# A change to a kernel

A Trainium2 kernel in raw Bass. Each change is traced through the code before it is run; then its result is given, and at the end why.

## The inputs

From the reference program:

~~~python
D_MODEL = 1024
BATCH = 1
SEQ = 512
DEPTH = 1
DEC_BATCH = 1
DEC_SEQ = 32
PAST_LEN = 256
CHUNK = 64
N_META = 16
ROPE_THETA = 500000.0
EPS = 1e-6
QBLOCK = 128
A_HEADS = 8
A_NOPE = 64
A_ROPE = 32
A_V = 64
A_QRANK = 256
A_KVRANK = 128
A_SCALE = (A_NOPE + A_ROPE) ** -0.5
B_HEADS = 8
B_HEAD_DIM = 64
B_ROT = B_HEAD_DIM // 4
B_SCALE = B_HEAD_DIM ** -0.5
IDX_HEADS = 8
IDX_DIM = 64
IDX_ROT = IDX_DIM // 4
IDX_TOPK = 256
IDX_W_SCALE = (IDX_HEADS * IDX_DIM) ** -0.5
PEER_HEADS = 8
PEER_DKEY = 128
N_KEYS = 128
N_EXPERTS = N_KEYS * N_KEYS
PEER_TOPK = 16
PEER_BLOCK = 256
IN_SPLITS = (A_QRANK, A_KVRANK, A_ROPE, B_HEADS * B_HEAD_DIM, B_HEAD_DIM, B_HEAD_DIM,
             IDX_HEADS * IDX_DIM, IDX_HEADS, IDX_DIM, D_MODEL, D_MODEL)
IN_COLS = A_QRANK + A_KVRANK + A_ROPE + B_HEADS * B_HEAD_DIM + 2 * B_HEAD_DIM + IDX_HEADS * IDX_DIM + IDX_HEADS + IDX_DIM + 2 * D_MODEL
kernel_name = 'hybrid_mla_dsa_peer_stream_step'
~~~

The reference program's inputs, by name, type and shape:

~~~text
x_prompt: float32 [1, 512, 1024]
x_sample: float32 [1, 32, 1024]
cache_a_latent: float32 [1, 1, 256, 128]
cache_a_kpe: float32 [1, 1, 256, 32]
cache_b_k: float32 [1, 1, 256, 64]
cache_b_v: float32 [1, 1, 256, 64]
cache_b_idx_k: float32 [1, 1, 256, 64]
meta_tokens: float32 [16, 1024]
ln1_g: float32 [1, 1024]
w_in: float32 [1, 1024, 3688]
a_q_norm_g: float32 [1, 256]
a_kv_norm_g: float32 [1, 128]
a_w_uq: float32 [1, 256, 768]
a_w_ukv: float32 [1, 128, 1024]
a_qk_g: float32 [1, 2, 96]
b_qk_g: float32 [1, 2, 64]
w_o_a: float32 [1, 512, 1024]
w_o_b: float32 [1, 512, 1024]
w_out: float32 [1, 1024, 1024]
ln2_g: float32 [1, 1024]
peer_wq: float32 [1, 1024, 1024]
peer_subkeys: float32 [1, 8, 2, 128, 64]
peer_u: float32 [1, 16384, 1024]
peer_v: float32 [1, 16384, 1024]
~~~

## The kernel

This version passes the check below. Parts that the changes do not touch are left out, as marked.

~~~python
import numpy as np
import concourse.bass as bass
from concourse import mybir
F32 = mybir.dt.float32
F32R = mybir.dt.float32r
BF16 = mybir.dt.bfloat16
U32 = mybir.dt.uint32
ALU = mybir.AluOpType
ACT = mybir.ActivationFunctionType
AX_X = mybir.AxisListType.X
P = 128
D = 1024
DC = D // P
SEQ, DEC, META, PAST = 512, 32, 16, 256
TOK = SEQ + DEC + META
NQ = SEQ + DEC
NT = 5
KEYS = META + SEQ + PAST + DEC
KPROMPT = META + SEQ
KCACHE = KPROMPT
KSAMPLE = KPROMPT + PAST
CHUNK = 64
EPS = 1e-6
THETA = 500000.0
H = 8
NOPE, ROPE, AV = 64, 32, 64
AQK = NOPE + ROPE
QRANK, KVRANK = 256, 128
HD = 64
BROT = HD // 4
A_SCALE = AQK ** -0.5
B_SCALE = HD ** -0.5
IDX_SCALE = (H * HD) ** -0.5
TOPK_P = min(256, SEQ // 4)
TOPK_S = min(256, (PAST + DEC) // 4)
C_KV = QRANK
C_KPE = C_KV + KVRANK
C_B = C_KPE + ROPE
NPAIR = H + 1
C_BV = C_B + NPAIR * 2 * HD
C_IW = C_BV + HD
COLS = C_IW + H
PJ = COLS // 4
assert PJ * 4 == COLS and PJ <= 512
NKEY = 128
PH = 8
TOPE = 16
SLOTS = PH * TOPE
HALF = NQ // 2
HIDE = -1e30
NEG = -3.0e38
TAKEN = -3.3e38
SEEN = -3.2e38
GAINS = KVRANK + ROPE + NPAIR * HD + AQK + NOPE
G_KPE = KVRANK
G_B = G_KPE + ROPE
G_Q = G_B + NPAIR * HD
G_KN = G_Q + AQK
TABS = 2 * ROPE + 2 * BROT
def rows_of(t):
    return P if t < 4 else DEC + META
def queries_of(t):
    return P if t < 4 else DEC
def key_columns(t):
    if t < 4:
        return [(0, P, META + P * t)]
    if t == 4:
        return [(0, DEC, KSAMPLE), (DEC, META, 0)]
    return [(0, P, KCACHE + P * (t - 5))]
class Plan:
    def __init__(self, nc, at):
        self.nc, self.at = nc, at
    def __call__(self, name, shape, dt=F32):
        size = int(np.prod(shape[1:])) * (2 if dt == BF16 else 4)
        size = (size + 31) // 32 * 32
        t = self.nc.alloc_sbuf_tensor_at(name, shape, dt, offset=self.at)
        self.at += size
        return t
BASE = 16512
class Chain:
    def __init__(self, eng):
        self.eng, self.n = eng, {}
    def __call__(self, ins, sem):
        ins.then_inc(sem, 1)
        self.n[sem.name] = self.n.get(sem.name, 0) + 1
        self.eng.wait_ge(sem, self.n[sem.name])
def mid(ap, n):
    return ap.unsqueeze(1).to_broadcast([ap.shape[0], n, ap.shape[1]])
def last(ap, n):
    return ap.unsqueeze(2).to_broadcast([ap.shape[0], ap.shape[1], n])
def project(nc, io, m, sem):
# ... lines 92 to 116 left out
    psum = lambda name, shape: nc.psum_tensor(name, shape, F32)
    with psum("ps_x", [P, DC, P]) as ps_x, psum("ps_pj", [P, 2, 512]) as ps_pj, \
            psum("ps_tr", [P, 2, 4, P]) as ps_tr, psum("ps_mm", [P, 2, 512]) as ps_mm, nc.Block() as block:
        s_x = [sem(f"a_x{t}") for t in range(NT)]
        s_win = [sem(f"a_win{c}") for c in range(4)]
# ... lines 122 to 158 left out
        before = {6: 5, 0: 6, 1: 0, 2: 1, 3: 2, 4: 3}
        def pair(buf, g):
            return buf[:, C_B + 2 * HD * g:C_B + 2 * HD * (g + 1)]
        @block.sync
        def _(sp):
            def load_x(t):
                if t < 4:
                    sp.dma_start(x2[t % 2][:, :], io.x_prompt[P * t:P * (t + 1), :]).then_inc(s_x[t], 16)
                else:
                    sp.dma_start(x2[t % 2][0:DEC, :], io.x_sample[:, :]).then_inc(s_x[t], 16)
                    sp.dma_start(x2[t % 2][DEC:DEC + META, :], io.meta_tokens[:, :]).then_inc(s_x[t], 16)
# ... lines 170 to 181 left out
            for t in range(NT):
# ... lines 183 to 186 left out
                buf = pr[t % 2]
                for dst, c0, n in ((0, C_KV, KVRANK), (1, C_KPE, ROPE), (2, C_B + 2 * HD * H, HD),
                                   (3, C_BV, HD), (4, C_B + 2 * HD * H + HD, HD)):
                    if t < 4:
                        sp.dma_start(io.new_p[dst][META + P * t:META + P * (t + 1), :],
                                     buf[:, c0:c0 + n]).then_inc(s_out[t % 2], 16)
                    else:
                        sp.dma_start(io.new_s[dst][:, :], buf[0:DEC, c0:c0 + n]).then_inc(s_out[0], 16)
                        sp.dma_start(io.new_p[dst][0:META, :],
                                     buf[DEC:DEC + META, c0:c0 + n]).then_inc(s_out[0], 16)
            sp.wait_ge(s_out[0], 16 * 5 * 4)
            sp.wait_ge(s_out[1], 16 * 5 * 2)
        @block.gpsimd
        def _(pool):
            nc.gpsimd.memset(ident[:, :], 0.0).then_inc(s_ident, 1)
            pool.wait_ge(s_ident, 1)
            nc.gpsimd.affine_select(out=ident[:, :], in_=ident[:, :], compare_op=ALU.not_equal, fill=1.0,
                                    base=0, pattern=[[-1, P]], channel_multiplier=1).then_inc(s_ident, 1)
        @block.scalar
        def _(act):
            act.dma_start(m.bik[0:HD, KCACHE:KSAMPLE], io.bk_t[:, :]).then_inc(s_cache, 16)
# ... lines 208 to 210 left out
            def root(n_sem, r_sem, n, dst, src):
                act.wait_ge(n_sem, n)
                nc.scalar.activation(dst, src, ACT.Sqrt).then_inc(r_sem, 1)
            def proj_out(t, quarters):
                r = rows_of(t)
                for c in quarters:
                    act.wait_ge(s_proj, 4 * t + c + 1)
                    if c == 0 and t >= 2:
                        act.wait_ge(s_out[t % 2], 16 * 5 * (t // 2))
                        act.wait_ge(s_tr, index[(t - 2, "pair", 2)] + 1)
                    nc.scalar.copy(pr[t % 2][0:r, PJ * c:PJ * (c + 1)],
                                   ps_pj[0:r, c % 2, 0:PJ]).then_inc(s_pr, 1)
            def tr_out(key):
# ... lines 224 to 228 left out
                if kind == "lat":
# ... lines 230 to 233 left out
                    for j in range(2):
                        nc.scalar.activation(cq[:, j, 0:r], bank[:, j, 0:r], ACT.Copy, scale=qg[:, j:j + 1])
                    nc.scalar.copy(lat[:, 0:r], bank[:, 2, 0:r]).then_inc(s_trc, 1)
                    return
                moves = []
                for r0, nr, k0 in key_columns(t):
                    if kind == "pair" and g == 2:
                        moves.append((m.bik[:, k0:k0 + nr], bank[:, 0, r0:r0 + nr]))
                    if kind == "k":
                        moves.append((m.kt[0:AQK, 4 * g:4 * g + 4, k0:k0 + nr], bank[0:AQK, :, r0:r0 + nr]))
                nq = queries_of(t)
                if kind == "pair" and g < 2:
                    moves.append((m.biq[:, 4 * g:4 * g + 4, P * t:P * t + nq], bank[:, :, 0:nq]))
                if kind == "q":
                    moves.append((m.qt[0:AQK, 4 * g:4 * g + 4, P * t:P * t + nq], bank[0:AQK, :, 0:nq]))
                for i, (dst, src) in enumerate(moves):
                    ins = nc.scalar.copy(dst, src)
                ins.then_inc(s_trc, 1)
            def mm_out(t, kind):
                r = rows_of(t) if t < NT else P
                for j in range(2):
                    act.wait_ge(s_mm, mm_index[(t, kind, j)] + 1)
                    if kind == "q":
                        if j == 0 and t:
                            act.wait_ge(s_tr, index[(t - 1, "q", 1)] + 1)
                        nc.scalar.copy(qf[0:r, 4 * j:4 * j + 4, :],
                                       ps_mm[0:r, j, 0:4 * AQK].rearrange("p (h c) -> p h c", h=4)
                                       ).then_inc(s_mmc, 1)
                    else:
                        if j == 0 and t in before:
                            act.wait_ge(s_tr, index[(before[t], "k", 1)] + 1)
                        kv = ps_mm[0:r, j, :].rearrange("p (h c) -> p h c", h=4)
                        nc.scalar.copy(kf[0:r, 4 * j:4 * j + 4, 0:NOPE], kv[:, :, 0:NOPE])
                        nc.scalar.copy(m.va[0:r, t, 4 * j:4 * j + 4, :], kv[:, :, NOPE:]).then_inc(s_mmc, 1)
            def root_latents(t):
                root(s_ms_l, s_rt_l, t + 1, stp[:, 2, 0:2], stp[:, 1, 0:2])
            def root_rows(t):
                lo = 0 if t < NT else 16
                root(s_ms_q, s_rt_q, turn_of[t] + 1, stq[:, 2, lo:24], stq[:, 1, lo:24])
# ... lines 273 to 301 left out
            act.wait_ge(s_cache, 16 * 4)
        @block.vector
        def _(dve):
            step = Chain(dve)
# ... lines 306 to 310 left out
            def x_scale(t):
                r = rows_of(t)
                dve.wait_ge(s_x[t], 16 if t < 4 else 32)
                if t:
                    dve.wait_ge(s_xT, DC * t)
                step(v.tensor_tensor_reduce(out=xs[0:r, :], in0=x2[t % 2][0:r, :], in1=x2[t % 2][0:r, :],
                                            scale=1.0, scalar=0.0, op0=ALU.mult, op1=ALU.add,
                                            accum_out=stx[0:r, 0:1]), s_step)
                v.tensor_scalar(stx[:, 1:2], stx[:, 0:1], 1.0 / D, EPS, ALU.mult, ALU.add).then_inc(s_ms_x, 1)
                dve.wait_ge(s_rt_x, t + 1)
                step(v.reciprocal(stx[:, 3:4], stx[:, 2:3]), s_step)
                step(v.tensor_scalar(xs[0:r, :], x2[t % 2][0:r, :], stx[0:r, 3:4], None, ALU.mult), s_xs)
            def hT_out(t):
                r = rows_of(t)
                for j in range(2):
                    dve.wait_ge(s_xT, DC * t + 4 * (j + 1))
                    v.tensor_tensor(m.ht[:, 4 * j:4 * j + 4, P * t:P * t + r], ps_x[:, 4 * j:4 * j + 4, 0:r],
                                    last(ln1[:, 4 * j:4 * j + 4], r), ALU.mult).then_inc(s_hT, 1)
            def rotate(x, cos, sin, n, half):
                r = x.shape[0]
                a = t1[0:r, 0:2 * n * half].rearrange("p (n k) -> p n k", n=n)
                b = t2[0:r, 0:2 * n * half].rearrange("p (n k) -> p n k", n=n)
                v.tensor_tensor(a, x, mid(cos, n), ALU.mult)
                v.tensor_tensor(b[:, :, 0:half], x[:, :, half:2 * half], mid(sin[:, 0:half], n), ALU.mult)
                step(v.tensor_tensor(b[:, :, half:2 * half], x[:, :, 0:half],
                                     mid(sin[:, half:2 * half], n), ALU.mult), s_step)
                return v.tensor_tensor(x, a, b, ALU.add)
# ... lines 338 to 428 left out
            for t in range(NT):
# ... lines 430 to 434 left out
                if t + 1 < NT:
                    latent_norm(t + 1)
        @block.tensor
        def _(pe):
            def x_transposes(t):
                r = rows_of(t)
                pe.wait_ge(s_xs, t + 1)
                if t:
                    pe.wait_ge(s_hT, 2 * t)
                for c in range(DC):
                    nc.tensor.transpose(ps_x[:, c, 0:r], xs[0:r, P * c:P * (c + 1)],
                                        ident[0:r, 0:r]).then_inc(s_xT, 1)
            def projection(t, quarters=range(4)):
                r = rows_of(t)
                pe.wait_ge(s_hT, 2 * t + 2)
                for c in quarters:
                    if t == 0:
                        pe.wait_ge(s_win[c], 16)
                    if 4 * t + c >= 2:
                        pe.wait_ge(s_pr, 4 * t + c - 1)
                    for k in range(DC):
                        ins = nc.tensor.matmul(ps_pj[0:r, c % 2, 0:PJ], m.ht[:, k, P * t:P * t + r],
                                               w_tok[:, c, k, :], start=(k == 0), stop=(k == DC - 1))
                    ins.then_inc(s_proj, 1)
# ... lines 459 to 518 left out
def attend(nc, io, m, sem):
# ... lines 520 to 539 left out
    N = len(units)
# ... lines 541 to 544 left out
    TURN, VALUES, LAG = 2, 3, 3
# ... lines 546 to 548 left out
    def keys(t):
        return (0, META + P * (t + 1)) if t < 4 else (KPROMPT, PAST + DEC)
    def blocks(t):
        if t < 4:
            return [(META + P * j, P, j) for j in range(t + 1)] + [(0, META, None)]
        return [(0, P, 5), (P, P, 6), (PAST, DEC, 4)]
    def value(kind, h, r, j):
        if kind == "mla":
            return m.va[0:r, j, h, :] if j is not None else vm[0:r, AV * h:AV * (h + 1)]
        return m.vb[0:r, j, :] if j is not None else vm[0:r, H * AV:]
    def halves(buf, t):
        q, nk = queries_of(t), keys(t)[1]
        return buf[0:q, 0:nk].rearrange("p (a k) -> p a k", a=2)
    psum = lambda name, shape: nc.psum_tensor(name, shape, F32)
    with psum("ps_sc", [P, 2, 2, 512]) as ps_sc, psum("ps_pt", [P, 4, P]) as ps_pt, \
            psum("ps_o", [P, 2, 512]) as ps_o, psum("ps_g", [P, 512]) as ps_g, nc.Block() as block:
        s_wg = [sem("b_wg0"), sem("b_wg1")]
        s_gate = sem("b_gate")
# ... lines 567 to 578 left out
        s_o = sem("b_o")
        @block.sync
        def _(sp):
            sp.dma_start(vm[:, 0:H * AV], m.va[DEC:DEC + META, 4, :, :].rearrange("p h c -> p (h c)")).then_inc(s_vm, 16)
            sp.dma_start(vm[:, H * AV:], m.vb[DEC:DEC + META, 4, :]).then_inc(s_vm, 16)
            for i in range(2 * DC):
                if i >= 2:
                    sp.wait_ge(s_gate, 2 * (i - 1))
                sp.dma_start(wg[i % 2][:, :, :], io.w_gate[i, :, :, :]).then_inc(s_wg[i % 2], 16)
        def turned_at(j, r, q):
            return ps_pt[0:r, j, 0:q] if j < 4 else ps_g[0:r, 0:q]
        def wait_consumed(eng, n):
            if n in idx_no:
                eng.wait_ge(s_rel, idx_no[n] + 1)
            else:
                eng.wait_ge(s_logit, att_no[n] + 1)
        @block.tensor
        def _(pe):
            def scores(n):
# ... lines 598 to 612 left out
            def turn(n):
                t, kind, h = units[n]
                q, i = queries_of(t), att_no[n]
                pe.wait_ge(s_prob, i + 1)
                if t == 3 and h == 0:
                    pe.wait_ge(s_gatec, len(gates))
                for j, (c, r, _) in enumerate(blocks(t)):
                    ins = nc.tensor.transpose(turned_at(j, r, q), prob[i % 3][0:q, c:c + r], ident[0:q, 0:q])
                ins.then_inc(s_pt, 1)
            def values(n):
# ... lines 623 to 625 left out
                pe.wait_ge(s_ptc, i + 1)
                if h == 0 and t:
                    pe.wait_ge(s_o, 2 * t - 1 + x)
                if i == 0:
# ... lines 630 to 635 left out
            def gate(g):
                i, hf = gates[g]
                if hf == 0:
                    pe.wait_ge(s_wg[i % 2], 16 * (i // 2 + 1))
                if g:
                    pe.wait_ge(s_gatec, g)
                for k in range(DC):
                    ins = nc.tensor.matmul(ps_g[:, 0:HALF], wg[i % 2][:, k, :], m.ht[:, k, HALF * hf:HALF * (hf + 1)],
                                           start=(k == 0), stop=(k == DC - 1))
                ins.then_inc(s_gate, 1)
            for n in range(N + VALUES):
# ... lines 647 to 652 left out
                if n in gate_at:
                    gate(gate_at[n])
        @block.scalar
        def _(act):
            def unit(n):
# ... lines 658 to 669 left out
                if i >= 3:
                    act.wait_ge(s_pt, i - 2)
                if h == 0 and t >= 2:
                    act.wait_ge(s_o, 2 * (t - 2) + 1 + x)
                nk = keys(t)[1]
                nc.scalar.activation(prob[i % 3][0:q, 0:nk], logit[i % 3][0:q, 0:nk], ACT.Exp,
                                     bias=mx[0:q, i % 3, 1:2], scale=A_SCALE if x == 0 else B_SCALE,
                                     accum_out=total[0:q, t % 2, x, h:h + 1]).then_inc(s_prob, 1)
            def turned(n):
                t, kind, h = units[n]
                q, i = queries_of(t), att_no[n]
                act.wait_ge(s_pt, i + 1)
                if i >= 2:
                    act.wait_ge(s_pv, i - 1)
                bl = blocks(t)
                full = sum(r == P for _, r, _ in bl)
                nc.scalar.copy(probT[i % 2][:, 0:full, 0:q], ps_pt[:, 0:full, 0:q])
                r = bl[-1][1]
                nc.scalar.copy(probT[i % 2][0:r, full, 0:q], turned_at(full, r, q)).then_inc(s_ptc, 1)
            for n in range(N + TURN):
                if n - TURN in att_no:
# ... lines 691 to 693 left out
                if n - 1 in gate_at:
                    g = gate_at[n - 1]
                    i, hf = gates[g]
                    act.wait_ge(s_gate, g + 1)
                    nc.scalar.copy(m.sg[:, i // DC, i % DC, HALF * hf:HALF * (hf + 1)],
                                   ps_g[:, 0:HALF]).then_inc(s_gatec, 1)
        @block.vector
        def _(dve):
            step = Chain(dve)
            v = nc.vector
            def index_unit(n):
                t, _, h = units[n]
                q, nk = queries_of(t), keys(t)[1]
                i = idx_no[n]
                dve.wait_ge(s_rel, i + 1)
                w = m.iw[0:q, t, h:h + 1]
                if h == 0:
                    step(v.tensor_scalar(score[0:q, 0:nk], rel[i % 2][0:q, 0:nk], w, None, ALU.mult), s_acc)
                else:
                    step(v.scalar_tensor_tensor(out=score[0:q, 0:nk], in0=rel[i % 2][0:q, 0:nk], scalar=w,
                                                in1=score[0:q, 0:nk], op0=ALU.mult, op1=ALU.add), s_acc)
            def hide_ahead(t):
                if t < 4:
                    nk = keys(t)[1]
                    step(v.memset(score[0:CHUNK, nk - CHUNK:nk], NEG), s_step)
            def choose_some(t, h):
                q, nk = queries_of(t), keys(t)[1]
                sc = score[0:q, 0:nk]
                rounds = (TOPK_P if t < 4 else TOPK_S) // 8
                assert rounds <= 2 * H
                for _ in range(2 * h, min(2 * h + 2, rounds)):
                    step(v.max(best[0:q, :], sc), s_step)
                    step(v.match_replace(sc, best[0:q, :], sc, TAKEN), s_step)
            def hide_unchosen(t):
                q, nk = queries_of(t), keys(t)[1]
                sc = score[0:q, 0:nk]
                step(v.tensor_scalar(biasB[0:q, 0:nk], sc, SEEN, HIDE, ALU.is_gt, ALU.mult), s_step)
                if t < 4:
                    step(v.tensor_tensor(biasB[0:q, 0:nk], biasB[0:q, 0:nk], biasA[0:q, KPROMPT - nk:], ALU.add),
                         s_step)
            def logits(n):
# ... lines 735 to 746 left out
                step(v.tensor_tensor_reduce(out=halves(logit[i % 3], t), in0=ps_sc[0:q, n % 2, :, 0:nk // 2],
                                            in1=bias, scale=1.0, scalar=NEG, op0=ALU.add, op1=ALU.max,
                                            accum_out=mx[0:q, i % 3, 0:1]), s_logit)
                v.tensor_scalar(mx[0:q, i % 3, 1:2], mx[0:q, i % 3, 0:1],
                                -(A_SCALE if kind == "mla" else B_SCALE), None, ALU.mult).then_inc(s_max, 1)
            def normalise(n):
                t, kind, _ = units[n]
                q, x = queries_of(t), 0 if kind == "mla" else 1
                dve.wait_ge(s_pv, att_no[n] + 1)
                step(v.reciprocal(inv[0:q, :], total[0:q, t % 2, x, :]), s_step)
                step(v.tensor_tensor(m.oab[0:q, t, x, :].rearrange("p (h c) -> p h c", h=H),
                                     ps_o[0:q, x, :].rearrange("p (h c) -> p h c", h=H),
                                     last(inv[0:q, :], AV), ALU.mult), s_o)
            step(v.memset(biasA[:, :], 0.0), s_step)
            step(v.memset(biasA[0:CHUNK, KPROMPT - CHUNK:], HIDE), s_step)
            for n in range(N + LAG):
# ... lines 763 to 774 left out
                k = n - LAG
                if k >= 0 and units[k][1] != "index" and units[k][2] == H - 1:
                    normalise(k)
def merge(nc, io, m, sem):
# ... lines 779 to 794 left out
    assert lo.at <= m.temps
    hrows = m.hrows = Plan(nc, m.temps)("hrows", [P, NT, D])
    m.wq0 = Plan(nc, lo.at)("wq0", [P, DC, P])
    m.after_wq0 = lo.at + DC * P * 4
# ... lines 799 to 801 left out
    with nc.psum_tensor("ps_m", [P, 8, 512], F32) as ps, nc.Block() as block:
# ... lines 803 to 818 left out
        s_h2 = sem("c_h2")
        @block.sync
        def _(sp):
            for x in range(2):
                sp.dma_start(wo[0][:, x, :, :], io.w_o[0, x, :, :, :]).then_inc(s_wo[0], 16)
            for x in range(2):
                sp.dma_start(wo[1][:, x, :, :], io.w_o[1, x, :, :, :]).then_inc(s_wo[1], 16)
            sp.dma_start(m.x[:, 0:4, :], io.x_prompt[:, :].rearrange("(t p) d -> p t d", p=P)).then_inc(s_x, 16)
            sp.dma_start(m.x[0:DEC, 4, :], io.x_sample[:, :]).then_inc(s_x, 16)
            sp.dma_start(ln2[:, :], io.ln2[:, :]).then_inc(s_ln, 16)
            for c in range(2):
                sp.dma_start(w_out[:, c, :, :], io.w_out[c, :, :, :]).then_inc(s_wout[c], 16)
            sp.dma_start(m.wq0[:, :, :], io.peer_wq[0, :, :, :]).then_inc(m.s_wq0, 16)
        @block.tensor
        def _(pe):
            for t in range(NT):
# ... lines 835 to 841 left out
                                                  ident[0:q, 0:q])
                    ins.then_inc(s_ot, 1)
            pe.wait_ge(s_otc, 2 * NT)
            for n in range(2 * DC):
                j, hf = n // 2, n % 2
                b = 2 * (n % 4)
                if n % 8 == 0:
                    pe.wait_ge(s_wo[n // 8], 32)
                if n >= 4:
                    pe.wait_ge(s_mt, n - 3)
                for x in range(2):
                    for k in range(4):
                        ins = nc.tensor.matmul(ps[:, b + x, 0:HALF], wo[j // 4][:, x, k, P * (j % 4):P * (j % 4 + 1)],
                                               ot[:, x, k, HALF * hf:HALF * (hf + 1)], start=(k == 0), stop=(k == 3))
                ins.then_inc(s_z, 1)
            pe.wait_ge(s_mt, 2 * DC)
            def out(t):
                q = queries_of(t)
                for c in range(2):
                    if t == 0:
                        pe.wait_ge(s_wout[c], 16)
                    n = 2 * t + c
                    if n >= 4:
                        pe.wait_ge(s_res, n - 3)
                    for k in range(DC):
                        ins = nc.tensor.matmul(ps[0:q, n % 4, :], mt[:, k, P * t:P * t + q], w_out[:, c, k, :],
                                               start=(k == 0), stop=(k == DC - 1))
                    ins.then_inc(s_y, 1)
            def turn(t):
                q = queries_of(t)
                pe.wait_ge(s_xs, t + 1)
                for c in range(DC):
                    n = 2 * t + c // 4
                    if c % 4 == 0 and n >= 4:
                        pe.wait_ge(s_h2, n - 3)
                    ins = nc.tensor.transpose(ps[:, 4 + n % 4, P * (c % 4):P * (c % 4) + q],
                                              hrows[0:q, t, P * c:P * (c + 1)], ident[0:q, 0:q])
                    if c % 4 == 3:
                        ins.then_inc(s_hT, 1)
            out(0)
            for t in range(NT):
                if t + 1 < NT:
                    out(t + 1)
                turn(t)
        @block.scalar
        def _(act):
            for n in range(2 * NT):
                t, x = n // 2, n % 2
                q = queries_of(t)
                act.wait_ge(s_ot, n + 1)
                nc.scalar.copy(ot[:, x, :, P * t:P * t + q],
                               ps[:, n % 8, :].rearrange("p (c k) -> p c k", c=4)[:, :, 0:q]).then_inc(s_otc, 1)
            for n in range(2 * DC):
                if n >= 2:
                    act.wait_ge(s_mt, n - 1)
                nc.scalar.activation(sg[:, n % 2, :, :], m.sg[:, :, n // 2, HALF * (n % 2):HALF * (n % 2 + 1)],
                                     ACT.Sigmoid).then_inc(s_sig, 1)
            for t in range(NT):
                act.wait_ge(s_ms, t + 1)
                nc.scalar.activation(st[:, 2:3], st[:, 1:2], ACT.Sqrt).then_inc(s_rt, 1)
        @block.vector
        def _(dve):
            step = Chain(dve)
            v = nc.vector
            step(v.memset(st[:, :], 1.0), s_step)
            for n in range(2 * DC):
                j, hf = n // 2, n % 2
                dve.wait_ge(s_sig, n + 1)
                dve.wait_ge(s_z, n + 1)
                step(v.tensor_tensor(part[:, :, :], sg[:, n % 2, :, :], ps[:, 2 * (n % 4):2 * (n % 4) + 2, 0:HALF],
                                     ALU.mult), s_step)
                step(v.tensor_tensor(mt[:, j, HALF * hf:HALF * (hf + 1)], part[:, 0, :], part[:, 1, :], ALU.add),
                     s_mt)
            dve.wait_ge(s_x, 32)
            dve.wait_ge(s_ln, 16)
            def residual(t):
                q = queries_of(t)
                for c in range(2):
                    n = 2 * t + c
                    dve.wait_ge(s_y, n + 1)
                    step(v.tensor_tensor(m.x[0:q, t, 512 * c:512 * (c + 1)], ps[0:q, n % 4, :],
                                         m.x[0:q, t, 512 * c:512 * (c + 1)], ALU.add), s_res)
            def norm(t):
                q = queries_of(t)
                step(v.tensor_tensor_reduce(out=hrows[0:q, t, :], in0=m.x[0:q, t, :], in1=m.x[0:q, t, :], scale=1.0,
                                            scalar=0.0, op0=ALU.mult, op1=ALU.add, accum_out=st[0:q, 0:1]), s_step)
                v.tensor_scalar(st[:, 1:2], st[:, 0:1], 1.0 / D, EPS, ALU.mult, ALU.add).then_inc(s_ms, 1)
                dve.wait_ge(s_rt, t + 1)
                step(v.reciprocal(st[:, 3:4], st[:, 2:3]), s_step)
                step(v.scalar_tensor_tensor(out=hrows[0:q, t, :], in0=m.x[0:q, t, :], scalar=st[0:q, 3:4],
                                            in1=ln2[0:q, :], op0=ALU.mult, op1=ALU.mult), s_xs)
            def columns(t):
                q = queries_of(t)
                for j in range(2):
                    n = 2 * t + j
                    dve.wait_ge(s_hT, n + 1)
                    v.tensor_copy(m.h2t[:, 4 * j:4 * j + 4, P * t:P * t + q],
                                  ps[:, 4 + n % 4, :].rearrange("p (c k) -> p c k", c=4)[:, :, 0:q]
                                  ).then_inc(s_h2, 1)
            for t in range(NT):
                residual(t)
                norm(t)
                if t:
                    columns(t - 1)
            columns(NT - 1)
def queries(nc, io, m, sem):
    m.qh = Plan(nc, m.low)("qh", [P, PH, NQ])
    m.keyb = Plan(nc, m.after_wq0)("keyb", [P, PH, 2, NKEY])
    hi = Plan(nc, m.temps + NT * D * 4)
    wq = [m.wq0] + [hi(f"wq{i}", [P, DC, P]) for i in (1, 2)]
    m.s_key = sem("q_key")
    with nc.psum_tensor("ps_q", [P, 2, 2, 512], F32) as ps, nc.Block() as block:
        s_wq = [m.s_wq0] + [sem(f"q_wq{i}") for i in (1, 2)]
        s_q = sem("q_q")
        s_zero = sem("q_zero")
        s_qc = sem("q_qc")
        @block.sync
        def _(sp):
            for h in range(1, PH):
                if h >= 3:
                    sp.wait_ge(s_q, h - 2)
                sp.dma_start(wq[h % 3][:, :, :], io.peer_wq[h, :, :, :]).then_inc(s_wq[h % 3], 16)
        @block.gpsimd
        def _(pool):
            nc.gpsimd.memset(m.keyb[:, :, :, :], 0.0).then_inc(s_zero, 1)
            pool.wait_ge(s_zero, 1)
            for a in range(2):
                pool.dma_start(m.keyb[HD * a:HD * (a + 1), :, a, :], io.subkeys[a, :, :, :]).then_inc(m.s_key, 16)
        @block.tensor
        def _(pe):
            for h in range(PH):
                pe.wait_ge(s_wq[h % 3], 16 * (h // 3 + 1))
                if h >= 2:
                    pe.wait_ge(s_qc, h - 1)
                for hf in range(2):
                    for k in range(DC):
                        ins = nc.tensor.matmul(ps[:, h % 2, hf, 0:HALF], wq[h % 3][:, k, :],
                                               m.h2t[:, k, HALF * hf:HALF * (hf + 1)],
                                               start=(k == 0), stop=(k == DC - 1))
                ins.then_inc(s_q, 1)
        @block.scalar
        def _(act):
            for h in range(PH):
                act.wait_ge(s_q, h + 1)
                nc.scalar.copy(m.qh[:, h, :].rearrange("p (a k) -> p a k", a=2),
                               ps[:, h % 2, :, 0:HALF]).then_inc(s_qc, 1)
SG = SLOTS // 4
TILE_COLS = [SLOTS] * 4 + [SG]
FIRST = [SLOTS * t for t in range(NT)]
NCOL = sum(TILE_COLS)
BATCH = 8
URING = 8
VRING = 13
LAG = 10
WLAG = 2
DRING = 4
PARTS = 21
assert NCOL % BATCH == 0 and SG % BATCH == 0
def tile_of(c):
    return min(c // SLOTS, NT - 1)
def retrieve(nc, io, m, sem):
    pl = Plan(nc, m.after_x)
    sc = [pl(f"sc{i}", [P, PH, 2, NKEY]) for i in range(2)]
    work = pl("work", [P, NKEY * 2])
    cand = pl("cand", [P, PH, TOPE * TOPE])
    hot = cand[:, :, :].rearrange("p h (i j) -> p (h i) j", i=TOPE)
    top = pl("top", [P, PH, TOPE])
    val = pl("val", [P, PH, 2, TOPE])
    ind = pl("ind", [P, PH, 2, TOPE], U32)
    pos = pl("pos", [P, PH, TOPE], U32)
    posb = pl("posb", [P, 2, SLOTS], U32)
    posf = pl("posf", [P, 2, SLOTS])
    indf = pl("indf", [P, PH, 2, TOPE])
    num = pl("num", [P, TOPE])
    pick = pl("pick", [P, 2, SLOTS])
    ssum = pl("ssum", [P, 2, PH])
    chosen = pl("chosen", [P, NT, 2, SLOTS])
    hsample = pl("hsample", [P, D])
    assert pl.at <= m.after_wq0, pl.at
    pl = Plan(nc, m.after_wq0 + PH * 2 * NKEY * 4)
    diag = pl("diag", [P, DRING, P])
    assert pl.at <= m.temps, pl.at
    pl = Plan(nc, m.temps + NT * D * 4)
    dots = pl("dots", [P, NCOL])
    gel = pl("gel", [P, NCOL])
    weight = pl("weight", [P, NCOL])
    sel = pl("sel", [P, DEC])
    chosen_s = pl("chosen_s", [P, 2, SG])
    urows = [pl(f"urows{i}", [P, D]) for i in range(URING)]
    vrows = [pl(f"vrows{i}", [P, D]) for i in range(VRING)]
    assert pl.at <= m.end, pl.at
    keyb, ident, hrows = m.keyb, m.ident, m.hrows
    def slots_of(t):
        return chosen[:, t, :, :] if t < NT - 1 else chosen_s[:, :, :]
    with nc.psum_tensor("ps_v", [P, 2, 2, 512], F32) as ps_v, \
            nc.psum_tensor("ps_k", [P, 2, 512], F32) as ps_k, nc.Block() as block:
        s_num = sem("d_num")
        s_s = sem("d_s")
        s_sc = sem("d_sc")
        s_used = sem("d_used")
        s_step = sem("d_step")
        s_shift = sem("d_shift")
        s_exp = sem("d_exp")
        s_pick = sem("d_pick")
        s_sel = sem("d_sel")
        s_rows = sem("d_rows")
        s_move = sem("d_move")
        s_u = [sem(f"d_u{i}") for i in range(URING)]
        s_v = [sem(f"d_v{i}") for i in range(VRING)]
        s_dot = sem("d_dot")
        s_gelu = sem("d_gelu")
        s_w = sem("d_w")
        s_diag = sem("d_diag")
        s_pv = sem("d_pv")
        s_y = sem("d_y")
        s_out = sem("d_out")
        @block.sync
        def _(sp):
            for g in range(4):
                sp.dma_start(hsample[DEC * g:DEC * (g + 1), :], hrows[0:DEC, NT - 1, :]).then_inc(s_rows, 16)
            sp.wait_ge(s_pick, NT)
            for g in range(4):
                sp.dma_start(chosen_s[DEC * g:DEC * (g + 1), :, :],
                             chosen[0:DEC, NT - 1, :, SG * g:SG * (g + 1)]).then_inc(s_move, 16)
            for t in range(NT):
                sp.wait_ge(s_y, 2 * t + 2)
                dst = io.y_prompt[P * t:P * (t + 1), :] if t < 4 else io.y_sample[:, :]
                sp.dma_start(dst, m.x[0:queries_of(t), t, :]).then_inc(s_out, 16)
            sp.wait_ge(s_out, 16 * NT)
        @block.gpsimd
        def _(pool):
            nc.gpsimd.iota(num[:, :], [[1, TOPE]], base=0, channel_multiplier=0,
                           allow_small_or_imprecise_dtypes=True).then_inc(s_num, 1)
            def index(c):
                t = tile_of(c)
                k = c - FIRST[t]
                return bass.IndirectOffsetOnAxis(ap=slots_of(t)[:, 0, k:k + 1].bitcast(U32), axis=0)
            for i in range(NCOL + LAG):
                if i < NCOL:
                    t = tile_of(i)
                    if i == FIRST[t]:
                        pool.wait_ge(s_pick, t + 1)
                        if t == NT - 1:
                            pool.wait_ge(s_move, 16 * 4)
                    if i >= URING:
                        pool.wait_ge(s_dot, i - URING + 1)
                    pool.indirect_dma_start(urows[i % URING][:, :], None, io.peer_u[:, :], index(i)
                                            ).then_inc(s_u[i % URING], 16)
                c = i - LAG
                if c >= 0:
                    if c >= VRING:
                        pool.wait_ge(s_pv, c - VRING + 1)
                    pool.indirect_dma_start(vrows[c % VRING][:, :], None, io.peer_v[:, :], index(c)
                                            ).then_inc(s_v[c % VRING], 16)
        @block.tensor
        def _(pe):
            def scores(t):
                q = queries_of(t)
                for g in range(4):
                    n = 4 * t + g
                    if n >= 2:
                        pe.wait_ge(s_sc, n - 1)
                    for i in range(2):
                        ins = nc.tensor.matmul(ps_k[0:q, g % 2, 2 * NKEY * i:2 * NKEY * (i + 1)],
                                               m.qh[:, 2 * g + i, P * t:P * t + q],
                                               keyb[:, 2 * g + i, :, :].rearrange("p a k -> p (a k)"),
                                               start=True, stop=True)
                    ins.then_inc(s_s, 1)
            def mix(c):
                t = tile_of(c)
                k, r = c - FIRST[t], queries_of(t)
                if k == 0 and t >= 2:
                    pe.wait_ge(s_y, 2 * (t - 1))
                pe.wait_ge(s_diag, c + 1)
                pe.wait_ge(s_v[c % VRING], 16 * (c // VRING + 1))
                for j in range(2):
                    ins = nc.tensor.matmul(ps_v[0:r, t % 2, j, :], diag[:, c % DRING, 0:r],
                                           vrows[c % VRING][:, 512 * j:512 * (j + 1)],
                                           start=(k == 0), stop=(k == TILE_COLS[t] - 1))
                ins.then_inc(s_pv, 1)
            pe.wait_ge(m.s_key, 32)
            scores(0)
            scores(1)
            for c in range(NCOL):
                t = tile_of(c)
                if c == FIRST[t] and t + 2 < NT:
                    scores(t + 2)
                mix(c)
        @block.scalar
        def _(act):
            def copy_scores(t):
                q = queries_of(t)
                if t >= 2:
                    act.wait_ge(s_used, t - 1)
                for g in range(4):
                    act.wait_ge(s_s, 4 * t + g + 1)
                    nc.scalar.copy(sc[t % 2][0:q, 2 * g:2 * g + 2, :, :].rearrange("p h a k -> p (h a k)"),
                                   ps_k[0:q, g % 2, :]).then_inc(s_sc, 1)
            def exponentials(t):
                q = queries_of(t)
                act.wait_ge(s_shift, t + 1)
                nc.scalar.activation(top[0:q, :, :], top[0:q, :, :], ACT.Exp).then_inc(s_exp, 1)
            copy_scores(0)
            copy_scores(1)
            exponentials(0)
            for b in range(NCOL // BATCH):
                c0 = BATCH * b
                t = tile_of(c0)
                if c0 == FIRST[t] and t + 2 < NT:
                    copy_scores(t + 2)
                if c0 - FIRST[t] == 12 * BATCH and t + 1 < NT:
                    exponentials(t + 1)
                act.wait_ge(s_dot, c0 + BATCH)
                nc.scalar.activation(gel[:, c0:c0 + BATCH], dots[:, c0:c0 + BATCH],
                                     ACT.Gelu_apprx_tanh).then_inc(s_gelu, 1)
                act.wait_ge(s_w, b + 1)
                if t == NT - 1:
                    act.wait_ge(s_sel, 1)
                r = queries_of(t)
                for c in range(c0, c0 + BATCH):
                    if c >= DRING:
                        act.wait_ge(s_pv, c - DRING + 1)
                    nc.scalar.activation(diag[:, c % DRING, 0:r], (ident if t < NT - 1 else sel)[:, 0:r], ACT.Copy,
                                         scale=weight[:, c:c + 1]).then_inc(s_diag, 1)
        @block.vector
        def _(dve):
            step = Chain(dve)
            v = nc.vector
            def top16(values, where, src, scratch):
                step(v.max(values[:, 0:8], src), s_step)
                v.max_index(where[:, 0:8], values[:, 0:8], src)
                step(v.match_replace(scratch, values[:, 0:8], src, TAKEN), s_step)
                step(v.max(values[:, 8:16], scratch), s_step)
                return v.max_index(where[:, 8:16], values[:, 8:16], scratch)
            def choose(t, part):
                q = queries_of(t)
                if part < PH:
                    if part == 0:
                        dve.wait_ge(s_sc, 4 * t + 4)
                    for a in range(2):
                        ins = top16(val[0:q, part, a, :], ind[0:q, part, a, :], sc[t % 2][0:q, part, a, :],
                                    work[0:q, NKEY * a:NKEY * (a + 1)])
                    step(ins, s_step if part < PH - 1 else s_used)
                elif part == PH:
                    c4 = cand[0:q].rearrange("p h (i j) -> p h i j", i=TOPE)
                    step(v.tensor_tensor(c4, val[0:q, :, 0, :].unsqueeze(3).to_broadcast([q, PH, TOPE, TOPE]),
                                         val[0:q, :, 1, :].unsqueeze(2).to_broadcast([q, PH, TOPE, TOPE]), ALU.add),
                         s_step)
                elif part <= 2 * PH:
                    h = part - PH - 1
                    step(top16(top[0:q, h, :], pos[0:q, h, :], cand[0:q, h, :], work[0:q, :]), s_step)
                elif part == 2 * PH + 1:
                    v.tensor_copy(ssum[0:q, 0, :], top[0:q, :, 0])
                    step(v.tensor_scalar(posb[0:q, 0, :], pos[0:q].rearrange("p h k -> p (h k)"), 4, None,
                                         ALU.logical_shift_right), s_step)
                    v.tensor_tensor(top[0:q], top[0:q], last(ssum[0:q, 0, :], TOPE), ALU.subtract).then_inc(s_shift, 1)
                    step(v.tensor_scalar(posb[0:q, 1, :], pos[0:q].rearrange("p h k -> p (h k)"), TOPE - 1, None,
                                         ALU.bitwise_and), s_step)
                    v.tensor_copy(posf[0:q], posb[0:q])
                    step(v.tensor_copy(indf[0:q], ind[0:q]), s_step)
                elif part <= 2 * PH + 3:
                    a = part - 2 * PH - 2
                    hot4 = hot[0:q].rearrange("p (h i) j -> p h i j", h=PH)
                    if t == 0 and a == 0:
                        dve.wait_ge(s_num, 1)
                    step(v.tensor_tensor(hot[0:q], last(posf[0:q, a, :], TOPE), mid(num[0:q, :], SLOTS),
                                         ALU.is_equal), s_step)
                    step(v.tensor_tensor(hot4, hot4, indf[0:q, :, a, :].unsqueeze(2).to_broadcast([q, PH, TOPE, TOPE]),
                                         ALU.mult), s_step)
                    step(v.tensor_reduce(pick[0:q, a, :], hot[0:q], AX_X, ALU.add), s_step)
                else:
                    v.scalar_tensor_tensor(out=chosen[0:q, t, 0, :].bitcast(U32), in0=pick[0:q, 0, :], scalar=float(NKEY),
                                           in1=pick[0:q, 1, :], op0=ALU.mult, op1=ALU.add)
                    dve.wait_ge(s_exp, t + 1)
                    step(v.tensor_reduce(ssum[0:q, 0, :], top[0:q], AX_X, ALU.add), s_step)
                    step(v.reciprocal(ssum[0:q, 1, :], ssum[0:q, 0, :]), s_step)
                    step(v.tensor_tensor(chosen[0:q, t, 1, :].rearrange("p (h k) -> p h k", h=PH), top[0:q],
                                         last(ssum[0:q, 1, :], TOPE), ALU.mult), s_pick)
            def dot(c):
                t = tile_of(c)
                h = hrows[:, t, :] if t < NT - 1 else hsample[:, :]
                if c == FIRST[NT - 1]:
                    dve.wait_ge(s_rows, 16 * 4)
                dve.wait_ge(s_u[c % URING], 16 * (c // URING + 1))
                v.tensor_tensor_reduce(out=urows[c % URING][:, :], in0=urows[c % URING][:, :], in1=h, scale=1.0, scalar=0.0,
                                       op0=ALU.mult, op1=ALU.add, accum_out=dots[:, c:c + 1]).then_inc(s_dot, 1)
            def weights(b):
                t = tile_of(BATCH * b)
                k = BATCH * b - FIRST[t]
                dve.wait_ge(s_gelu, b + 1)
                if t == NT - 1 and k == 0:
                    dve.wait_ge(s_move, 16 * 4)
                v.tensor_tensor(weight[:, BATCH * b:BATCH * (b + 1)], gel[:, BATCH * b:BATCH * (b + 1)],
                                slots_of(t)[:, 1, k:k + BATCH], ALU.mult).then_inc(s_w, 1)
            def finish(t):
                q = queries_of(t)
                dve.wait_ge(s_pv, FIRST[t] + TILE_COLS[t])
                for j in range(2):
                    v.tensor_tensor(m.x[0:q, t, 512 * j:512 * (j + 1)], ps_v[0:q, t % 2, j, :],
                                    m.x[0:q, t, 512 * j:512 * (j + 1)], ALU.add).then_inc(s_y, 1)
            v.tensor_reduce(sel[:, :], ident[:, :].rearrange("p (g t) -> p t g", g=4), AX_X, ALU.add).then_inc(s_sel, 1)
            for part in range(PARTS):
                choose(0, part)
            for c in range(NCOL):
                t = tile_of(c)
                k = c - FIRST[t]
                dot(c)
                if c % BATCH == WLAG - 1 and c >= BATCH:
                    weights(c // BATCH - 1)
                if k % 5 == 4 and k // 5 < PARTS and t + 1 < NT:
                    choose(t + 1, k // 5)
                if k == 24 and t:
                    finish(t - 1)
            weights(NCOL // BATCH - 1)
            finish(NT - 1)
class Names:
    pass
def hybrid_step(nc, io):
    m = Names()
    m.end = 229344
    pl = Plan(nc, BASE)
    m.ident = pl("ident", [P, P])
    m.low = pl.at
    m.ht = pl("ht", [P, DC, TOK])
    m.keep = pl.at
    m.kt = pl("kt", [P, H, KEYS])
    m.qt = pl("qt", [P, H, NQ])
    m.biq = pl("biq", [P, H, NQ])
    m.bik = pl("bik", [P, KEYS])
    m.va = pl("va", [P, 7, H, AV])
    m.vb = pl("vb", [P, 7, HD])
    m.iw = pl("iw", [P, NT, H])
    m.temps = pl.at
    sem = nc.alloc_semaphore
    project(nc, io, m, sem)
    attend(nc, io, m, sem)
    merge(nc, io, m, sem)
    queries(nc, io, m, sem)
    retrieve(nc, io, m, sem)
def rotary_tables():
    pos = np.concatenate([META + np.arange(SEQ), PAST + np.arange(DEC), np.arange(META)]).astype(np.float32)
    parts = []
    for rot in (ROPE, BROT):
        half = rot // 2
        inv = np.float32(THETA) ** (-np.arange(half, dtype=np.float32) * np.float32(2.0 / rot))
        ang = pos[:, None] * inv.astype(np.float32)[None, :]
        c, s = np.cos(ang), np.sin(ang)
        parts += [c, c, -s, s]
    flat = np.zeros((NT * P, TABS), np.float32)
    flat[:TOK] = np.concatenate(parts, axis=1)
    return flat.reshape(NT, P, TABS).transpose(1, 0, 2)
def lay_out(x):
    a = {k: np.asarray(v) for k, v in x.items()}
    rows = lambda w: w.reshape(-1, P, w.shape[-1]).transpose(1, 0, 2)
    w_in = a["w_in"][0]
    cut = np.cumsum([QRANK, KVRANK, ROPE, H * HD, HD, HD, H * HD, H, HD, D])
    cq, ckv, kpe, bq, bk, bv, iq, iw, ik, ga, gb = np.split(w_in, cut, axis=1)
    pairs = np.stack([np.concatenate([bq, bk], 1).reshape(D, NPAIR, HD),
                      np.concatenate([iq, ik], 1).reshape(D, NPAIR, HD)], axis=2).reshape(D, -1)
    gate = np.concatenate([ga, gb], 1).reshape(DC, P, 2 * DC, P).transpose(2, 1, 0, 3)
    w_o = np.stack([rows(a["w_o_a"][0]), rows(a["w_o_b"][0])])
    g = a["a_qk_g"][0]
    gains = np.concatenate([a["a_kv_norm_g"][0], g[1, NOPE:], np.tile(a["b_qk_g"][0, 0], H), a["b_qk_g"][0, 1],
                            g[0], g[1, :NOPE]])
    return {
        "x_prompt": a["x_prompt"][0], "x_sample": a["x_sample"][0], "meta_tokens": a["meta_tokens"],
        "w_tok": np.concatenate([cq, ckv, kpe, pairs, bv, iw], 1).reshape(DC, P, 4, PJ).transpose(2, 1, 0, 3),
        "w_gate": gate,
        "tabs": rotary_tables(),
        "gains": np.broadcast_to(gains, (P, GAINS)),
        "ln1": a["ln1_g"][0].reshape(DC, P).T, "ln2": np.broadcast_to(a["ln2_g"][0], (P, D)),
        "q_gain": a["a_q_norm_g"][0].reshape(2, P).T,
        "w_uq": rows(a["a_w_uq"][0]), "w_ukv": a["a_w_ukv"][0],
        "lat_t": a["cache_a_latent"][0, 0].T, "cache_kpe": a["cache_a_kpe"][0, 0],
        "bk_t": a["cache_b_k"][0, 0].T, "ik_t": a["cache_b_idx_k"][0, 0].T, "cache_bv": a["cache_b_v"][0, 0],
        "w_o": w_o.reshape(2, P, 4, 2, 512).transpose(3, 0, 1, 2, 4),
        "w_out": rows(a["w_out"][0]).reshape(P, DC, 2, 512).transpose(2, 0, 1, 3),
        "peer_wq": a["peer_wq"][0].reshape(DC, P, PH, P).transpose(2, 1, 0, 3),
        "subkeys": a["peer_subkeys"][0].transpose(1, 3, 0, 2),
        "peer_u": a["peer_u"][0], "peer_v": a["peer_v"][0],
    }
_OUTS = [("y_prompt", (SEQ, D)), ("y_sample", (DEC, D))]
_OUTS += [(f"new_{s}_{i}", (n, w)) for s, n in (("p", META + SEQ), ("s", DEC))
          for i, w in enumerate((KVRANK, ROPE, HD, HD, HD))]
def kernel(**inputs):
    import concourse.bacc as bacc
    from concourse.bass_utils import run_bass_kernel_spmd
    nc = bacc.Bacc("TRN2", target_bir_lowering=False, num_devices=1)
    io = Names()
    arrays = {}
    for name, a in lay_out(inputs).items():
        a = np.ascontiguousarray(a)
        arrays[f"in_{name}"] = a
        t = nc.dram_tensor(f"in_{name}", a.shape, mybir.dt.from_np(a.dtype), kind="ExternalInput").ap()
        io.__dict__[name] = t
    outs = {}
    for name, shape in _OUTS:
        outs[name] = nc.dram_tensor(f"out_{name}", shape, F32, kind="ExternalOutput").ap()
    io.y_prompt, io.y_sample = outs["y_prompt"], outs["y_sample"]
    io.new_p = [outs[f"new_p_{i}"] for i in range(5)]
    io.new_s = [outs[f"new_s_{i}"] for i in range(5)]
    hybrid_step(nc, io)
    got = run_bass_kernel_spmd(nc, [arrays], core_ids=[0]).results[0]
    y = [got["out_y_prompt"][None], got["out_y_sample"][None]]
    return tuple(y + [got[f"out_{name}"][None, None] for name, _ in _OUTS[2:]])
~~~

## The check

Each version is built for the chip and then run in the instruction-level simulator with its race detector on. The run must end, and the outputs must be finite and agree with the reference within bounds. A version can fail by a data race, a semaphore race, a deadlock, NaN or inf, wrong values, a read of memory that it has not written, or a refusal by the build. The simulator fills memory that was never written with NaN and refuses most reads of bytes that still belong to an earlier tile.

## Change 1, to the kernel above

~~~diff
--- before.py
+++ after.py
@@ -1034,7 +1034,8 @@
     def slots_of(t):
         return chosen[:, t, :, :] if t < NT - 1 else chosen_s[:, :, :]
     with nc.psum_tensor("ps_v", [P, 2, 2, 512], F32) as ps_v, \
-            nc.psum_tensor("ps_k", [P, 2, 512], F32) as ps_k, nc.Block() as block:
+            nc.psum_tensor("ps_k", [P, 2, 512], F32) as ps_k, \
+            nc.psum_tensor("ps_h", [P, D], F32) as ps_h, nc.Block() as block:
         s_num = sem("d_num")
         s_s = sem("d_s")
         s_sc = sem("d_sc")
@@ -1046,6 +1047,7 @@
         s_sel = sem("d_sel")
         s_rows = sem("d_rows")
         s_move = sem("d_move")
+        s_h = sem("d_h")
         s_u = [sem(f"d_u{i}") for i in range(URING)]
         s_v = [sem(f"d_v{i}") for i in range(VRING)]
         s_dot = sem("d_dot")
@@ -1141,8 +1143,17 @@
                 q = queries_of(t)
                 act.wait_ge(s_shift, t + 1)
                 nc.scalar.activation(top[0:q, :, :], top[0:q, :, :], ACT.Exp).then_inc(s_exp, 1)
+            def rows_out(t):
+                if t:
+                    act.wait_ge(s_dot, FIRST[t])
+                if t == NT - 1:
+                    act.wait_ge(s_rows, 16 * 4)
+                h = hrows[:, t, :] if t < NT - 1 else hsample[:, :]
+                for j in range(2):
+                    nc.scalar.copy(ps_h[:, 512 * j:512 * (j + 1)], h[:, 512 * j:512 * (j + 1)]).then_inc(s_h, 1)
             copy_scores(0)
             copy_scores(1)
+            rows_out(0)
             exponentials(0)
             for b in range(NCOL // BATCH):
                 c0 = BATCH * b
@@ -1154,6 +1165,8 @@
                 act.wait_ge(s_dot, c0 + BATCH)
                 nc.scalar.activation(gel[:, c0:c0 + BATCH], dots[:, c0:c0 + BATCH],
                                      ACT.Gelu_apprx_tanh).then_inc(s_gelu, 1)
+                if t + 1 < NT and c0 + BATCH == FIRST[t + 1]:
+                    rows_out(t + 1)
                 act.wait_ge(s_w, b + 1)
                 if t == NT - 1:
                     act.wait_ge(s_sel, 1)
@@ -1219,11 +1232,10 @@
                                          last(ssum[0:q, 1, :], TOPE), ALU.mult), s_pick)
             def dot(c):
                 t = tile_of(c)
-                h = hrows[:, t, :] if t < NT - 1 else hsample[:, :]
-                if c == FIRST[NT - 1]:
-                    dve.wait_ge(s_rows, 16 * 4)
+                if c == FIRST[t]:
+                    dve.wait_ge(s_h, 2 * t + 2)
                 dve.wait_ge(s_u[c % URING], 16 * (c // URING + 1))
-                v.tensor_tensor_reduce(out=urows[c % URING][:, :], in0=urows[c % URING][:, :], in1=h, scale=1.0, scalar=0.0,
+                v.tensor_tensor_reduce(out=urows[c % URING][:, :], in0=urows[c % URING][:, :], in1=ps_h[:, :], scale=1.0, scalar=0.0,
                                        op0=ALU.mult, op1=ALU.add, accum_out=dots[:, c:c + 1]).then_inc(s_dot, 1)
             def weights(b):
                 t = tile_of(BATCH * b)
~~~

### Trace

1. The hunks, in order.
 - Tensors: adds `ps_h`, `[P, D]` F32 in PSUM, beside `ps_v` and `ps_k`.
 - Semaphores: adds `s_h` ("d_h").
 - ScalarE: defines `rows_out(t)`, which waits on `s_dot` and `s_rows`, reads `hrows` or `hsample`, writes `ps_h` in two halves and increments `s_h`. `rows_out(0)` is called before `exponentials(0)`.
 - ScalarE batch loop: `rows_out(t + 1)` is called in the last batch of each tile, after the Gelu and before the `s_w` wait.
 - VectorE `dot`: the `s_rows` wait goes, a wait on `s_h` comes, and `in1` becomes `ps_h[:, :]`.

2. PSUM space. `ps_v` is 2 * 2 * 512 * 4 = 8192 bytes per partition, `ps_k` is 2 * 512 * 4 = 4096, and `ps_h` is 1024 * 4 = 4096. The sum is 16384 bytes, exactly the eight banks of 2 KiB. The `ps_q` tensor of `queries` and `ps_m` of `merge` belong to `with` statements that have ended. `ps_m` alone took 8 * 512 * 4 = 16384 bytes, so all eight banks can be given out. Every size is a whole number of banks, so `ps_h` shares no bank with `ps_v` or `ps_k`, in whatever order they are placed.

3. Are the new operands legal? `nc.scalar.copy(ps_h[:, 512 * j:512 * (j + 1)], ...)` writes 512 fp32, one bank, from SBUF. The Trainium skill's PSUM page permits ScalarE writes of 4-byte dtypes. `v.tensor_tensor_reduce(out=urows..., in0=urows..., in1=ps_h[:, :])` has one SBUF and one PSUM tensor input; that same page limits a VectorE instruction to a single PSUM tensor input, and only `in1` is one. The read crosses from one bank to the next as 1024 contiguous fp32. The advanced-details page states that TRN2 may read several banks with one instruction, and `part` in `merge` is already made from `ps[:, 2 * (n % 4):2 * (n % 4) + 2, 0:HALF]`, two banks. Shapes match: `[128, 1024]` on both inputs and the output. No GpSimd, DMA or TensorE instruction touches `ps_h`.

4. Who writes the source rows before ScalarE reads them? For t = 0 to 3, `h = hrows[:, t, :]`. In `merge`, `norm(t)` writes `hrows[0:q, t, :]` with q = 128 for these tiles, all partitions. That lies in an earlier Block. Is a new cross-engine dependency left open, since the old reader was VectorE itself? The printed program already depends on the Block end for this: sync reads `hrows[0:DEC, NT - 1, :]` as its first instruction with no wait, and TensorE reads `m.qh`, written by ScalarE in `queries`, with only `m.s_key` waited on. The block boundary orders engines, so `rows_out(0)` with no wait reads finished data. `queries` places `wq1` and `wq2` at `m.temps + NT * D * 4`, past the end of `hrows`, and `retrieve` places `dots` and the rest there too. Nothing overwrites `hrows`.

5. The fifth tile takes `hsample[:, :]`. Four DMAs fill partitions 0-31, 32-63, 64-95 and 96-127, each adding 16 to `s_rows`. `rows_out(4)` has `act.wait_ge(s_rows, 16 * 4)`; 64 is the full count of all four, so no intermediate value can pass it. The removed VectorE wait protected only the `hsample` read in `dot`, and that read is gone. Other VectorE reads of moved data use `s_move` in `weights`, which is kept. VectorE reaches the data through `s_h`.

6. First fill: does `dot(0)` read `ps_h` too early? `rows_out(0)` increments `s_h` to 2 after both copies. `dot(0)` has c == FIRST[0], so it waits for `2 * 0 + 2 = 2`. Both halves, hence both banks, are complete. Later dots of tile 0 follow on the same queue behind that wait.

7. Refill at a tile edge, t = 0 to 1. In batch b = 15, c0 = 120 and c0 + 8 = 128 = FIRST[1]. ScalarE has waited `s_dot >= 128`, and `rows_out(1)` repeats `s_dot >= FIRST[1] = 128`. Only dots increment `s_dot`, each once, on VectorE's strict FIFO, so 128 means dots 0 to 127 are complete. `dot(128)` waits `s_h >= 4`. ScalarE therefore overwrites banks that nobody reads, and the read starts after copies 3 and 4. That removes both the data race and a collision of ScalarE's write with VectorE's read in one bank.

8. Middle and last edges. For t + 1 = 2, batch 31 ends at 256 and `dot(256)` waits for 6; for 3, batch 47 ends at 384 and the wait is for 8. For t + 1 = 4, batch 63 has c0 = 504, 504 + 8 = 512 = FIRST[4], and `dot(512)` waits for 10. Total increments are 5 * 2 = 10. In tile 4, `t + 1 < NT` is false, so no refill happens. NCOL = 4 * 128 + 32 = 544, and dots 512 to 543 all read the sample rows. The layout of `hsample` by groups is what `sel` and `chosen_s` expect, as before.

9. Can VectorE's new wait at `dot(128)` close a cycle? ScalarE must reach `rows_out(1)`. Before it lie the batch 14 diagonals, which need `s_w >= 15`, from `weights(14)` issued at c = 121, and `s_pv` up to 116 for column 119. TensorE's mixes up to 115 need earlier diagonals, `s_v` and, at tile starts, scores. `scores(2)` at c = 0 needs `s_sc`, raised by `copy_scores(2)` in batch 0, which needs `s_used >= 1`, given by `choose(0, 7)` long before. Batch 15 itself needs `s_dot >= 128`, whose dots all precede `dot(128)`. `weights(15)` comes at c = 129, after the blocked dot, and this is the dangerous one: had `rows_out` followed `act.wait_ge(s_w, b + 1)` with b = 15, both engines would wait for ever. The call stands before that wait, so `dot(128)` is released.

10. The same edge with other suppliers. `dot(c)` needs `urows` gathers; GpSimd's gather i waits `s_dot >= i - 7`. At i = 127 it also issues `vrows` gather 117, which waits `s_pv >= 105`; mixes 0 to 104 need diagonals from batches 0 to 13, available by then. At t = 4, `rows_out(4)` waits for `s_rows`, whose DMAs are sync's first instructions with nothing in front. `finish(t - 1)` is at k = 24, after the edge, and the mixes of tile t + 1 wait for `s_y` only of tile t - 1, already past when the edge to t + 1 is reached. At tile 1's k = 24, `finish(0)` needs `s_pv >= 128`; the batch 15 diagonals need `weights(15)` at c = 129, which is past the released dot. No cycle.

11. Start-up order on ScalarE: `copy_scores(0)`, `copy_scores(1)`, `rows_out(0)`, `exponentials(0)`. VectorE at `choose(0, 20)` waits `s_exp >= 1`, which sits behind two wait-free copies. `exponentials(0)` still waits only for `s_shift >= 1`, from part 17. Nothing is blocked.

12. Values. A fp32 copy changes no operand of the dot product, and `Copy` is used on fp32 data elsewhere in the kernel. All bytes of `ps_h` are written before each read, so the NaN fill is never seen. The one added semaphore brings this phase to 40 names; parts of other phases are left out, but the printed ones are fewer than the 256 on the core, of which some are reserved.

13. Weighing: no fault was found. The riskiest new access is ScalarE's refill of `ps_h` between tiles. It is closed by `act.wait_ge(s_dot, FIRST[t])` on one side and `dve.wait_ge(s_h, 2 * t + 2)` on the other, with the call placed before the `s_w` wait. The forecast is that the version passes.

Verdict before the run: it passes the check (chance of passing: 94 in 100).

### Result

The version passed the check. It also gave the right result on a Trainium2 chip.

## Why change 1 passed

A near version deadlocked:

~~~text
DeadlockException: Deadlock detected!
simulate(): machine quiescent with 5 timeline(s) still parked — deadlock:
  Core 0: ACT waits for DVE, DVE waits for ACT.
  Core 0: ACT is stuck at I-12368 (EventSemaphore, just before kernel.py:1177): d_w (Sem214) is 15 and must be >= 16. DVE I-14190 (TensorTensor, kernel.py:1246) would add 1, but comes 5 instructions after I-14185, where DVE is stuck; 52 more instructions would add to it.
  Core 0: DVE is stuck at I-14185 (EventSemaphore, just before kernel.py:1238): d_h (Sem190) is 2 and must be >= 4. ACT I-12394 (TensorCopy, kernel.py:1153) would add 1, but comes 14 instructions after I-12368, where ACT is stuck; 7 more instructions would add to it.
[cut]
~~~

From that version to this one:

~~~diff
--- before.py
+++ after.py
@@ -1163,9 +1163,9 @@
                 if c0 - FIRST[t] == 12 * BATCH and t + 1 < NT:
                     exponentials(t + 1)
-                if c0 == FIRST[t] and t:
-                    rows_out(t)
                 act.wait_ge(s_dot, c0 + BATCH)
                 nc.scalar.activation(gel[:, c0:c0 + BATCH], dots[:, c0:c0 + BATCH],
                                      ACT.Gelu_apprx_tanh).then_inc(s_gelu, 1)
+                if t + 1 < NT and c0 + BATCH == FIRST[t + 1]:
+                    rows_out(t + 1)
                 act.wait_ge(s_w, b + 1)
                 if t == NT - 1:
~~~

Filling `ps_h` ties ScalarE and VectorE both ways at each tile edge. `dot(128)` waits in `dve.wait_ge(s_h, 2 * t + 2)` for 4. VectorE issues `weights(15)` only at c = 129, behind that dot. ScalarE's batch 15 holds `act.wait_ge(s_w, b + 1)`, ahead of its diagonals, which needs 16, so the refill must come before that wait.

The passing version does so: `c0 + BATCH == FIRST[t + 1]` holds at c0 = 120, and `rows_out(t + 1)` stands between the Gelu and the `s_w` wait. The near version called `rows_out(t)` at `c0 == FIRST[t]`, in batch 16, after it. Its message shows the cycle: ACT stuck with `d_w` at 15, needing 16; DVE stuck with `d_h` at 2, needing 4. I-14190, which would raise `d_w`, lies behind DVE's stop, and I-12394, which would raise `d_h`, behind ACT's.

The early refill is also safe for the data. `act.wait_ge(s_dot, FIRST[t])` holds it until dots 0 to 127 have completed, and `dot(128)` reads after both copies. So no write meets a read in either bank. The deciding rule, that an engine cannot reach an instruction behind its own unmet wait, is read from the code and confirmed by the message.

The trace in hindsight. The forecast was right. Step 9 decided it: it placed `weights(15)` after the blocked dot and said that a refill behind `act.wait_ge(s_w, b + 1)` with b = 15 would stop both engines; the near run stopped exactly there, `d_w` at 15 and `d_h` at 2. Recounted: 16384 bytes of PSUM, `s_h` reaching 10, `weights(14)` at c = 121, gather 117 waiting for 105, 40 semaphores in the phase. The pass settles the doubts on PSUM space and on the reads of `hrows` across the Block end; the right result on the chip supports the two-bank PSUM operand of step 3. No step rested on left-out lines, save that step 12 did not count the semaphores of the other phases.

To carry over. When one engine refills a shared single buffer for another at a loop edge, list the refiller's waits ahead of the refill and check that none needs an instruction which the reader issues after its own wait for that refill.
